# A change to a kernel

A Trainium2 kernel in Tile. Each change is traced through the code before it is run; then its result is given, and at the end why.

## The inputs

From the reference program:

~~~python
D_MODEL = 1024
BATCH = 1
SEQ = 512
DEPTH = 2
RET_HEADS = 4
RET_DK = 128
RET_DV = 128
RET_CHUNK = 128
RET_THETA = 10000.0
DIL_HEADS = 8
DIL_DH = 64
DIL_PATTERNS = ((128, 1), (512, 4), (2048, 16))
DIL_BLOCK = 128
ROPE_THETA = 500000.0
ROT_DIM = DIL_DH // 4
GLA_HEADS = 4
GLA_DK = (D_MODEL // 2) // GLA_HEADS
GLA_DV = D_MODEL // GLA_HEADS
GLA_LOWRANK = 16
GLA_TAU = 16.0
GLA_CHUNK = 64
FFN_HIDDEN = 2816
EPS = 1e-6
EVEN_SIZES = (RET_HEADS * RET_DK, RET_HEADS * RET_DK, RET_HEADS * RET_DV, RET_HEADS * RET_DV,
              DIL_HEADS * DIL_DH, DIL_HEADS * DIL_DH, DIL_HEADS * DIL_DH)
EVEN_IN = sum(EVEN_SIZES)
EVEN_MIX = RET_HEADS * RET_DV + DIL_HEADS * DIL_DH
GLA_SIZES = (GLA_HEADS * GLA_DK, GLA_HEADS * GLA_DK, GLA_HEADS * GLA_DV, GLA_HEADS * GLA_DV, GLA_LOWRANK)
GLA_IN = sum(GLA_SIZES)
GLA_MIX = GLA_HEADS * GLA_DV
kernel_name = "hybrid_retention_dilated_gla_macaron"
_drawn_inputs = setup_inputs
def setup_inputs(seed: int = 0) -> dict:
    key = jax.random.key(seed)
    ks = jax.random.split(key, 24)
    n_even = (DEPTH + 1) // 2
    n_odd = DEPTH // 2
    f32 = jnp.float32
    def w(k, shape, fan_in):
        return jax.random.normal(k, shape, f32) * (fan_in ** -0.5)
    def gain(k, shape):
        return 1.0 + 0.05 * jax.random.normal(k, shape, f32)
    return {
        "x": jax.random.normal(ks[0], (BATCH, SEQ, D_MODEL), f32),
        "ffn_pre_norm": gain(ks[1], (DEPTH, D_MODEL)),
        "ffn_pre_w_gate": w(ks[2], (DEPTH, D_MODEL, FFN_HIDDEN), D_MODEL),
        "ffn_pre_w_up": w(ks[3], (DEPTH, D_MODEL, FFN_HIDDEN), D_MODEL),
        "ffn_pre_w_down": w(ks[4], (DEPTH, FFN_HIDDEN, D_MODEL), FFN_HIDDEN),
        "mix_norm": gain(ks[5], (DEPTH, D_MODEL)),
        "ab_w_in": w(ks[6], (n_even, D_MODEL, EVEN_IN), D_MODEL),
        "ab_w_out": w(ks[7], (n_even, EVEN_MIX, D_MODEL), EVEN_MIX),
        "gla_w_in": w(ks[8], (n_odd, D_MODEL, GLA_IN), D_MODEL),
        "gla_w_a2": w(ks[9], (n_odd, GLA_LOWRANK, GLA_HEADS * GLA_DK), GLA_LOWRANK),
        "gla_b_a": 0.1 * jax.random.normal(ks[10], (n_odd, GLA_HEADS * GLA_DK), f32),
        "gla_w_out": w(ks[11], (n_odd, GLA_MIX, D_MODEL), GLA_MIX),
        "ffn_post_norm": gain(ks[12], (DEPTH, D_MODEL)),
        "ffn_post_w_gate": w(ks[13], (DEPTH, D_MODEL, FFN_HIDDEN), D_MODEL),
        "ffn_post_w_up": w(ks[14], (DEPTH, D_MODEL, FFN_HIDDEN), D_MODEL),
        "ffn_post_w_down": w(ks[15], (DEPTH, FFN_HIDDEN, D_MODEL), FFN_HIDDEN),
        "final_norm": gain(ks[16], (D_MODEL,)),
    }
def setup_inputs(seed=0):
    import zlib
    import numpy as np
    out = dict(_drawn_inputs(seed))
    spreads = {}
    factors = {'gla_b_a': 2.693}
    for name, (base, spread) in spreads.items():
        noise = np.random.default_rng([zlib.crc32(name.encode()), seed]).standard_normal(out[name].shape)
        drawn = base * np.exp(spread * noise) if base else spread * noise
        out[name] = __import__('jax').numpy.asarray(drawn.astype(out[name].dtype))
    for name, factor in factors.items():
        out[name] = (out[name] * factor).astype(out[name].dtype)
    return out
~~~

## The kernel

This version passes the check below. Parts that the changes do not touch are left out, as marked.

~~~python
import math
from contextlib import ExitStack, contextmanager
import numpy as np
import concourse.bacc as bacc
import concourse.bass as bass
import concourse.tile as tile
from concourse import mybir
from concourse._compat import with_exitstack
from concourse.bass_utils import run_bass_kernel_spmd
F32 = mybir.dt.float32
F32R = mybir.dt.float32r
AF = mybir.ActivationFunctionType
ALU = mybir.AluOpType
AX = mybir.AxisListType
PSUM = bass.MemoryType.PSUM
P = 128
T = 512
NT = T // P
D = 1024
KD = D // P
FF = 2816
KF = FF // P
EPS = 1e-6
WC = 1024
LOOK = 3
AHEAD, SUMS = 4, 6
HELD = 4
PASS3 = 0.65
H = T // 2
HEAD = 2
GROUPS = ((0, 1), (2, 3), (4, 5), (6, 7), (8,), (9, 10))
BLOCKS = ((2, 3), (4, 5), (6, 7), (8, 9), (10,))
XGB = 9
EVEN_GAP, ODD_GAP = 16, 96
WARM = 12
RET_HEADS, RET_DK = 4, 128
DIL_HEADS, DIL_DH = 8, 64
GLA_HEADS, GLA_DK, GLA_DV = 4, 128, 256
GLA_LOW = 16
GLA_TAU = 16.0
BIG = 1.0e30
def split2(x):
    return x.rearrange("p (a b) -> p a b", b=P)
class Trunk:
    def __init__(self, ctx, tc, a):
        self.tc, self.nc, self.a = tc, tc.nc, a
        pool = lambda name, **kw: ctx.enter_context(tc.tile_pool(name=name, **kw))
        self.const = pool("const", bufs=1)
        self.keep = pool("keep", bufs=1)
        self.xg = pool("xg", bufs=XGB)
        self.wpool = pool("wpool", bufs=4)
        self.misc = pool("misc", bufs=1)
        self.n = 0
        self.plan, self.ready, self.pending = [], [], []
    def uid(self, s):
        self.n += 1
        return f"{s}_{self.n}"
    @contextmanager
    def banks(self, **tags):
        with self.tc.tile_pool(name=self.uid("ps"), bufs=1, space=PSUM, reuse_waits="tile") as self.ps:
            self.tags = tags
            yield
    def psum(self, tag):
        return self.ps.tile([P, T], F32, tag=tag, name=self.uid(tag), bufs=self.tags[tag])
    def t2k(self, pool, tag, dtype=F32, bufs=None, shape=None):
        kw = {} if bufs is None else {"bufs": bufs}
        return pool.tile(shape or [P, T], dtype, tag=tag, name=self.uid(tag), **kw)
    def weights(self):
        while self.plan and self.room(self.plan[0][0]):
            self.ahead()
        return self.ready.pop(0)[1]
    def ahead(self):
        kind, step = self.plan.pop(0)
        self.ready.append((kind, step()))
    def room(self, kind):
        n = sum(k == kind for k, _ in self.ready)
        return n <= LOOK if kind == "w" else n < AHEAD and len(self.ready) < AHEAD + 2
    def load_w(self, src, cols):
        nc = self.nc
        raw = self.t2k(self.wpool, "wraw", shape=[P, WC], bufs=2)
        nc.sync.dma_start(out=raw[:, :cols], in_=src)
        return self.cut(self.wpool, "w", raw, cols, WC)
    def cut(self, pool, tag, raw, cols, width, bufs=None):
        nc = self.nc
        hi = self.t2k(pool, tag + "hi", F32R, bufs, shape=[P, width])
        lo = self.t2k(pool, tag + "lo", F32R, bufs, shape=[P, width])
        self.halved = nc.scalar.copy(out=hi[:, :cols], in_=raw[:, :cols]).ins
        nc.vector.tensor_tensor(out=lo[:, :cols], in0=raw[:, :cols], in1=hi[:, :cols].bitcast(F32), op=ALU.subtract)
        return hi, lo
    def classic(self, src, cols):
        return "w", lambda: self.load_w(src, cols)
    def block_plan(self, src):
# ... lines 93 to 95 left out
        def high(key, x):
            if not self.spaced:
                self.spaced = True
                self.t2k(self.fpool, "space", bufs=1, shape=[P, 16])
            hi = self.t2k(self.fpool, "shi", F32R, SUMS, shape=[P, T])
            nc.scalar.copy(out=hi, in_=x)
            st[key] = (hi, x)
        def low(key):
            hi, x = st[key]
            lo = self.t2k(self.fpool, "slo", F32R, SUMS, shape=[P, T])
            nc.vector.tensor_tensor(out=lo, in0=x, in1=hi.bitcast(F32), op=ALU.subtract)
            return hi, lo
        def add(out, a, b):
            nc.vector.tensor_tensor(out=out, in0=a, in1=b, op=ALU.add)
        def c0():
# ... lines 111 to 122 left out
        def s1():
            high("s2", st["raw"][:, q[0]])
            return low("s1")
        def s2():
            raw = st["raw"]
            high("s3", st["s3"])
            add(raw[:, q[1]], raw[:, q[1]], raw[:, q[0]])
            return low("s2")
        def s3():
            high("a22", st["raw"][:, q[3]])
            return low("s3")
        def a22():
            high("s4", st["raw"][:, q[1]])
            return low("a22")
        def s4():
            return low("s4")
        return [("w", c0), ("s", s1), ("s", s2), ("s", s3), ("s", a22), ("s", s4)]
    def hook(self):
        if self.pending:
            with self.tc.issue_after(self.last):
                self.pending.pop(0)()
    def fill(self, filler, us):
        while us > 0:
            t = next(filler, None)
            if t is None:
                return
            us -= t
    def weave(self, main, filler):
        for us in main:
            self.fill(filler, us)
    def halves(self, pool, tag, src, bufs):
        nc = self.nc
        hi = self.t2k(pool, tag + "h", F32R, bufs)
        lo = self.t2k(pool, tag + "l", F32R, bufs)
        nc.scalar.copy(out=hi, in_=src)
        nc.vector.tensor_tensor(out=lo, in0=src, in1=hi.bitcast(F32), op=ALU.subtract)
        return hi, lo
    def mm3(self, out, w, x, first, last):
        mm = self.nc.tensor.matmul
        mm(out, lhsT=w[0], rhs=x[0], start=first, stop=False)
        mm(out, lhsT=w[0], rhs=x[1], start=False, stop=False)
        self.last = mm(out, lhsT=w[1], rhs=x[0], start=False, stop=last).ins
    def setup(self):
        nc, a = self.nc, self.a
        self.ones = self.const.tile([P, P], F32, name="ones")
        nc.vector.memset(self.ones, 1.0)
        self.ones_r = self.const.tile([P, P], F32R, name="ones_r")
        nc.vector.tensor_copy(out=self.ones_r, in_=self.ones)
        self.mhalf = self.const.tile([P, 8], F32, name="mhalf")
        nc.vector.memset(self.mhalf, -0.5)
        nc.scalar.copy(out=self.t2k(self.misc, "warm", shape=[P, 8]), in_=self.mhalf)
        flat = self.t2k(self.misc, "diag", F32R, bufs=1)
        nc.vector.tensor_copy(out=split2(flat), in_=self.ones.unsqueeze(1).broadcast_to([P, NT, P]))
        with self.banks(sc=1):
            ps = self.psum("sc")
            for _ in range(WARM):
                nc.tensor.matmul(ps, lhsT=self.ones_r, rhs=flat, start=True, stop=True)
        self.gain = self.const.tile([P, 7 * KD], F32, name="gain")
        nc.scalar.dma_start(out=self.gain, in_=a["gains"])
        self.ident = self.const.tile([P, P], F32, name="ident")
        nc.scalar.dma_start(out=self.ident, in_=a["ident"])
        self.x = [self.keep.tile([P, T], F32, name=f"x{k}", tag=f"x{k}") for k in range(KD)]
        self.h = []
        for k in range(KD):
            nc.sync.dma_start(out=self.x[k], in_=a["x"][:, k, :])
            self.scaled(k, 0)
            if k == 0:
                self.ahead()
        for _ in range(2):
            self.ahead()
        with self.tc.tile_pool(name="start", bufs=1, reuse_waits="tile") as pool:
            parts = []
            with self.tc.issue_after(self.halved):
                for k in range(KD):
                    sq = self.t2k(pool, f"sq{k}")
                    nc.scalar.activation(out=sq, in_=self.x[k], func=AF.Square)
                    if k == 0:
                        parts.append(sq)
                    else:
                        nc.vector.tensor_tensor(out=parts[0], in0=parts[0], in1=sq, op=ALU.add)
        self.pending = [lambda: None] * 4 + [lambda: self.stats_cols(parts), self.stats_rows]
    def scaled(self, k, idx):
        nc = self.nc
        g = self.gain[:, idx * KD + k: idx * KD + k + 1]
        hi = self.t2k(self.xg, "xgh", F32R)
        lo = self.t2k(self.xg, "xgl", F32R)
        nc.scalar.activation(out=hi, in_=self.x[k], func=AF.Copy, scale=g)
        nc.vector.scalar_tensor_tensor(out=lo, in0=self.x[k], scalar=g, in1=hi.bitcast(F32), op0=ALU.mult, op1=ALU.subtract)
        if k == 0:
            self.h = []
        self.h.append((hi, lo))
    def prep(self, k, idx):
        self.scaled(k, idx)
        self.squares(k)
    def squares(self, k):
        nc = self.nc
        sq = self.t2k(self.misc, "sqa") if k == 0 else self.t2k(self.misc, "sq", bufs=2)
        nc.scalar.activation(out=sq, in_=self.x[k], func=AF.Square)
        if k == 0:
            self.sqacc = sq
            return
        nc.gpsimd.tensor_tensor(out=self.sqacc, in0=self.sqacc, in1=sq, op=ALU.add)
        if k == KD - 1:
            acc = self.sqacc
            self.pending = [lambda: None, lambda: self.stats_cols([acc]), self.stats_rows]
    def rstd_cols(self, cols, parts, n, out, nt=NT):
        nc = self.nc
        for t in range(nt):
            for i, p in enumerate(parts):
                nc.tensor.matmul(cols[:, t:t + 1], lhsT=p[:, t * P:(t + 1) * P], rhs=self.ones[:, 0:1],
                                 start=i == 0, stop=i == len(parts) - 1)
        v = self.t2k(self.misc, "var", bufs=2, shape=[P, NT])
        nc.vector.tensor_scalar(out=v[:, :nt], in0=cols[:, 0:nt], scalar1=1.0 / n, scalar2=EPS, op0=ALU.mult, op1=ALU.add)
        nc.gpsimd.tensor_tensor(out=out[:, :nt], in0=v[:, :nt], in1=self.mhalf[:, 0:nt], op=ALU.pow)
    def rows(self, cols, tag, nt=NT, second=None):
        nc = self.nc
        ps = self.psum(tag)
        half = self.t2k(self.misc, "colh", F32R, bufs=2, shape=[P, 2, NT])
        ident = self.ident.unsqueeze(1).broadcast_to([P, nt, P])
        nc.vector.tensor_copy(out=half[:, 0, :nt], in_=cols[:, :nt])
        nc.vector.tensor_tensor(out=half[:, 1, :nt], in0=cols[:, :nt], in1=half[:, 0, :nt].bitcast(F32), op=ALU.subtract)
        for i in range(2):
            diag = second if i and second is not None else self.t2k(self.misc, "diag", F32R, bufs=1)
            nc.vector.tensor_tensor(out=split2(diag[:, :nt * P]), in0=ident, in1=half[:, i, :nt].bitcast(F32).unsqueeze(2).broadcast_to([P, nt, P]),
                                    op=ALU.mult)
            nc.tensor.matmul(ps[:, :nt * P], lhsT=self.ones_r, rhs=diag[:, :nt * P], start=i == 0, stop=i == 1)
        return ps
    def stats_cols(self, parts):
        self.rcol = self.t2k(self.misc, "rcol", bufs=2, shape=[P, NT])
        self.rstd_cols(self.psum("sc"), parts, D, self.rcol)
    def stats_rows(self):
        ps = self.rows(self.rcol, "sc")
        self.rrow = self.t2k(self.misc, "rrow", bufs=1)
        self.nc.scalar.copy(out=self.rrow, in_=ps)
    def proj_steps(self, done):
        w = self.weights()
        ps = self.psum("pj")
        for k in range(KD):
            s = slice(k * P, (k + 1) * P)
            self.mm3(ps, (w[0][:, s], w[1][:, s]), self.h[k], k == 0, k == KD - 1)
            if k < KD - 1:
                yield PASS3
        done(ps)
        yield PASS3
    def proj_t(self):
        out = []
        for k, _ in enumerate(self.proj_steps(out.append)):
            if k % (KD // 2) == KD // 2 - 1:
                self.hook()
        return out[0]
    def proj_n_steps(self, tags, done):
        ps = [self.psum(t) for t in tags]
        per = WC // T
        for c in range(KD // per):
            w = self.weights()
            for t in range(NT):
                ts = slice(t * P, (t + 1) * P)
                for i in range(per):
                    k = c * per + i
                    s = slice(i * T, (i + 1) * T)
                    hi, lo = self.h[k]
                    self.mm3(ps[t], (hi[:, ts], lo[:, ts]), (w[0][:, s], w[1][:, s]), k == 0, k == KD - 1)
                if c == KD // per - 1:
                    done(t, ps[t])
                yield per * PASS3
    def out_steps(self, order, early, tags, idx):
        nc = self.nc
        first = []
        for d in range(KD):
            w = self.weights()
            ps = self.psum(tags[d % len(tags)])
            first.append((d, w, ps))
            ks = order[:early] if d < HELD else order
            for i, k in enumerate(ks):
                s = slice(k * P, (k + 1) * P)
                self.mm3(ps, (w[0][:, s], w[1][:, s]), self.cat[k], i == 0, i == KD - 1)
                if d < HELD:
                    yield PASS3
            if d < HELD - 1:
                continue
            for e, w, ps in first:
                for i, k in enumerate(order[early:] if e < HELD else []):
                    s = slice(k * P, (k + 1) * P)
                    self.mm3(ps, (w[0][:, s], w[1][:, s]), self.cat[k], False, early + i == KD - 1)
                nc.vector.tensor_tensor(out=self.x[e], in0=ps, in1=self.x[e], op=ALU.add)
                self.scaled(e, idx)
                self.squares(e)
            first = []
    def moving(self, g):
        nc = self.nc
        for k in range(KD // 2):
# ... lines 314 to 331 left out
            yield
    def product(self, out, w, at, slot, first):
        ts = slice(slot * H, (slot + 1) * H)
        mm = self.nc.tensor.matmul
        for k in range(KD // 2):
            s = slice(at + k * P, at + (k + 1) * P)
            hi, lo = (x[:, ts] for x in self.hs[k])
            mm(out, lhsT=w[0][:, s], rhs=hi, start=first and k == 0, stop=False, skip_group_check=True)
            mm(out, lhsT=w[0][:, s], rhs=lo, start=False, stop=False, skip_group_check=True)
            self.last = mm(out, lhsT=w[1][:, s], rhs=hi, start=False, stop=k == KD // 2 - 1, skip_group_check=True).ins
    def block(self, fill):
        nc = self.nc
        a, b = self.psum("pj"), self.psum("pj")
        part = self.t2k(self.fpool, "part", bufs=2, shape=[P, 3 * H])
# ... lines 346 to 361 left out
        return a, part
    def keep_act(self, sg):
        for i in range(2):
            hi = self.t2k(self.xg, "xgh", F32R)
            lo = self.t2k(self.xg, "xgl", F32R)
            x = sg[:, i * T:(i + 1) * T]
            nc = self.nc
            nc.scalar.copy(out=hi, in_=x)
            nc.vector.tensor_tensor(out=lo, in0=x, in1=hi.bitcast(F32), op=ALU.subtract)
            self.act.append((hi, lo))
    def ffn(self, f, nxt):
        nc, tc = self.nc, self.tc
        gi = (0, 2, 3, 5)[f]
        with tc.tile_pool(name=self.uid("ffn"), bufs=1, reuse_waits="tile") as self.fpool, self.banks(pj=7, sc=1):
            self.act, self.hs, self.spaced = [], [], False
            new_sg = lambda: self.t2k(self.fpool, "sg", bufs=2, shape=[P, 2 * T])
            def glu(g, u, out):
                us = self.t2k(self.fpool, "part", bufs=2, shape=[P, 3 * H])[:, :T]
                nc.vector.tensor_tensor(out=out, in0=g, in1=self.rrow, op=ALU.mult)
                nc.scalar.activation(out=out, in_=out, func=AF.Silu)
                nc.vector.tensor_tensor(out=us, in0=u, in1=self.rrow, op=ALU.mult)
                nc.vector.tensor_tensor(out=out, in0=us, in1=out, op=ALU.mult)
            held, heads = [], []
            build = self.moving(gi)
            def head():
                n, g, u = held.pop(0)
                if n % 2 == 0:
                    heads.append(self.t2k(self.fpool, "head", shape=[P, 2 * T], bufs=1) if n == 0 else new_sg())
                glu(g, u, heads[-1][:, n % 2 * T:(n % 2 + 1) * T])
            last = None
            for p in range(4 * HEAD):
                ps = self.proj_t()
                if p % 2:
                    held.append((p // 2, last, ps))
                last = ps
                if p >= 2:
                    next(build, None)
                if p >= 3 and p % 2:
                    head()
            head()
            for sg in heads:
                self.keep_act(sg)
            for before, group in zip(GROUPS, BLOCKS):
                calls = 4 * len(group)
                order = [KD * (i + 1) // calls - KD * i // calls for i in range(calls)]
                tiles = iter(range(KD))
                share = iter(order)
                def fill():
                    for _ in range(next(share)):
                        self.down_tile(next(tiles), before, False, nxt)
                for p in group:
                    sg = new_sg()
                    a, c = self.block(fill)
                    nc.scalar.activation(out=sg[:, :T], in_=c[:, :T], func=AF.Silu)
                    nc.scalar.activation(out=sg[:, T:T + H], in_=a[:, :H], func=AF.Silu, scale=-1.0)
                    nc.scalar.activation(out=sg[:, T + H:], in_=c[:, T:], func=AF.Silu, scale=-1.0)
                    a, c = self.block(fill)
                    neg = dict(scalar=-1.0, op0=ALU.mult, op1=ALU.mult)
                    nc.vector.tensor_tensor(out=sg[:, :T], in0=c[:, :T], in1=sg[:, :T], op=ALU.mult)
                    nc.vector.scalar_tensor_tensor(out=sg[:, T:T + H], in0=a[:, :H], in1=sg[:, T:T + H], **neg)
                    nc.vector.scalar_tensor_tensor(out=sg[:, T + H:], in0=c[:, T:], in1=sg[:, T + H:], **neg)
                    self.keep_act(sg)
            self.last_group(GROUPS[-1], nxt)
    def down_mm(self, ps, w, at, acts, ts, first, last):
        for i, (hi, lo) in enumerate(acts):
            s = slice(at + i * P, at + (i + 1) * P)
            self.mm3(ps, (w[0][:, s], w[1][:, s]), (hi[:, ts], lo[:, ts]), first and i == 0, last and i == len(acts) - 1)
    def chunk(self, d, group):
        n = 2 * len(group) * P
        per = WC // n
        if d % per == 0:
            self.dw = self.weights()
        return self.dw, d % per * n
    def down_tile(self, d, group, final, nxt):
        nc = self.nc
        w, at = self.chunk(d, group)
        ps = self.psum("pj")
        acts = self.act[2 * group[0]:2 * group[-1] + 2]
        self.down_mm(ps, w, at, acts, slice(0, T), True, True)
        nc.vector.scalar_tensor_tensor(out=self.x[d], in0=ps, scalar=0.5, in1=self.x[d], op0=ALU.mult, op1=ALU.add)
    def last_group(self, group, nxt):
        nc = self.nc
        acts = self.act[2 * group[0]:2 * group[-1] + 2]
        n, m = len(acts), len(acts) - 2
        first = []
        for d in range(KD):
            w, at = self.chunk(d, group)
            if nxt is None and d == KD - 1:
                self.pending = []
                for half in range(2):
                    self.last_half(d, w, at, acts, slice(half * T // 2, (half + 1) * T // 2))
                while self.pending:
                    self.hook()
                break
            ps = self.psum("pj")
            first.append((d, w, at, ps))
            if d < 3:
                self.down_mm(ps, w, at, acts[:m], slice(0, T), True, False)
            if d < 2:
                continue
            for e, w, at, ps in first:
                if e < 3:
                    self.down_mm(ps, w, at + m * P, acts[m:], slice(0, T), False, True)
                else:
                    self.down_mm(ps, w, at, acts, slice(0, T), True, True)
                nc.vector.scalar_tensor_tensor(out=self.x[e], in0=ps, scalar=0.5, in1=self.x[e], op0=ALU.mult, op1=ALU.add)
                if nxt is not None and e < XGB - n:
                    self.scaled(e, nxt)
                self.squares(e)
            first = []
        if nxt is not None:
            for e in range(XGB - n, KD):
                self.scaled(e, nxt)
    def last_half(self, d, w, at, acts, ts):
        nc = self.nc
        n = ts.stop - ts.start
        ps = self.psum("pj")
        self.down_mm(ps[:, :n], w, at, acts[:2], ts, True, False)
        self.hook()
        self.down_mm(ps[:, :n], w, at + 2 * P, acts[2:], ts, False, True)
        self.hook()
        x = self.x[d][:, ts]
        nc.vector.scalar_tensor_tensor(out=x, in0=ps[:, :n], scalar=0.5, in1=x, op0=ALU.mult, op1=ALU.add)
        self.hook()
        sq = self.t2k(self.misc, "sq", bufs=2)
        nc.scalar.activation(out=sq[:, :n], in_=x, func=AF.Square)
        col = self.t2k(self.misc, "rcol", bufs=2, shape=[P, NT])
        row = []
        def store(k0, k1):
            for k in range(k0, k1):
                x = self.x[k][:, ts]
                g = self.gain[:, 6 * KD + k: 6 * KD + k + 1]
                nc.vector.scalar_tensor_tensor(out=x, in0=x, scalar=g, in1=row[0][:, :n], op0=ALU.mult, op1=ALU.mult)
                (nc.sync if k % 2 else nc.scalar).dma_start(out=self.a["out"][:, k, ts], in_=x)
        def spread():
            row.append(self.rows(col, "pj", n // P, self.t2k(self.fpool, "s3", F32R, 1)))
        acc = self.sqacc[:, ts]
        cols = lambda: self.rstd_cols(self.psum("pj"), [acc, sq], D, col, n // P)
        if ts.start == 0:
            self.first_store = store
            self.pending = [cols, spread]
        else:
            first = self.first_store
            self.pending = [lambda: first(0, 4), cols, lambda: first(4, 6), spread, lambda: first(6, KD), lambda: store(0, KD)]
    def rotate(self, pool, ps, cos, sin, out, shift):
        nc = self.nc
        t = self.t2k(pool, "rot", bufs=2)
        if shift is None:
            hf = P // 2
            nc.vector.tensor_tensor(out=t[:hf], in0=ps[hf:], in1=sin[:hf], op=ALU.mult)
            nc.vector.tensor_tensor(out=t[hf:], in0=ps[:hf], in1=sin[hf:], op=ALU.mult)
        else:
            nc.vector.stream_shuffle(out=t, in_=ps, mask=shift)
            nc.vector.tensor_tensor(out=t, in0=t, in1=sin, op=ALU.mult)
        nc.vector.tensor_tensor(out=out, in0=ps, in1=cos, op=ALU.mult)
        nc.vector.tensor_tensor(out=out, in0=out, in1=t, op=ALU.add)
    def table(self, pool, tag, src, bufs, scaled):
        nc = self.nc
        t = self.t2k(pool, tag, bufs=bufs)
        nc.scalar.dma_start(out=t, in_=src)
        if scaled:
            nc.vector.tensor_tensor(out=t, in0=t, in1=self.rrow, op=ALU.mult)
        return t
    def centered(self, pool, ps, t, width):
        nc = self.nc
        nh = T // width
        v = self.t2k(pool, "v", bufs=self.vbufs)
        nc.scalar.activation(out=v, in_=ps, func=AF.Copy, scale=self.rcol[:, t:t + 1])
        vv = v.rearrange("p (h e) -> p h e", h=nh)
        mu = self.t2k(self.misc, "mu", bufs=2, shape=[P, nh])
        nc.vector.tensor_reduce(out=mu, in_=vv, axis=AX.X, op=ALU.add)
        nc.vector.tensor_scalar(out=mu, in0=mu, scalar1=1.0 / width, scalar2=None, op0=ALU.mult)
        nc.vector.tensor_tensor(out=vv, in0=vv, in1=mu.unsqueeze(2).broadcast_to([P, nh, width]), op=ALU.subtract)
        return v
    def norm_steps(self, pool, outs, gates, cat, sq_tag, sq_bufs):
        nc = self.nc
        sqs = []
        for o in outs:
            s = self.t2k(pool, sq_tag, bufs=sq_bufs)
            nc.scalar.activation(out=s, in_=o, func=AF.Square)
            sqs.append(s)
        for s in sqs[1:]:
            nc.vector.tensor_tensor(out=sqs[0], in0=sqs[0], in1=s, op=ALU.add)
        yield 1.5
        col = self.t2k(self.misc, "hcol", bufs=2, shape=[P, NT])
        self.rstd_cols(self.psum("sc"), sqs[:1], P * len(outs), col)
        yield 5.5
        row = self.rows(col, "sc")
        for o, g, c in zip(outs, gates, cat):
            g = g()
            nc.vector.tensor_tensor(out=g, in0=row, in1=g, op=ALU.mult)
            nc.vector.tensor_tensor(out=g, in0=o, in1=g, op=ALU.mult)
            self.cat[c] = self.halves(pool, "cat", g, KD)
        yield 3.0
    def gate(self, pool, ps):
        nc = self.nc
        g = self.t2k(pool, "gate", bufs=self.gbufs)
        nc.vector.tensor_tensor(out=g, in0=ps, in1=self.rrow, op=ALU.mult)
        nc.scalar.activation(out=g, in_=g, func=AF.Silu)
        return g
    def mixer_even(self, nxt):
        nc, tc, a = self.nc, self.tc, self.a
        self.cat = [None] * KD
        self.vbufs, self.gbufs = 8, 3
        swap = list(range(8, 16)) + list(range(8)) + list(range(16, 32))
        with tc.tile_pool(name="even", bufs=1, reuse_waits="tile") as pool, self.banks(pj=4, sc=2, tp=1, o=1):
            pool.tile([P, EVEN_GAP], F32, name=self.uid("gap"), tag="gap")
            mask = pool.tile([P, 10 * P], F32, name="mask", tag="mask")
            nc.scalar.dma_start(out=mask, in_=a["dil_mask"])
            dqk, rqk, gates, dv, rv = [], [], [], [], []
            tables = {}
            def turned(to, kind, shift):
                def done(ps):
                    hi = self.t2k(pool, "qkh", F32R, 6)
                    lo = self.t2k(pool, "qkl", F32R, 6)
                    t = self.t2k(pool, "turn", bufs=1)
                    self.rotate(pool, ps, *tables[kind], t, shift)
                    nc.scalar.copy(out=hi, in_=t)
                    nc.vector.tensor_tensor(out=lo, in0=t, in1=hi.bitcast(F32), op=ALU.subtract)
                    to.append((hi, lo))
                return done
            def load_tables(kind):
                tables[kind] = [self.table(pool, n, a[f"{kind}_{n}"], 2, True) for n in ("cos", "sin")]
            def dv_done(t, ps):
                vt = self.t2k(pool, "v", bufs=self.vbufs)
                nc.scalar.activation(out=vt, in_=ps, func=AF.Copy, scale=self.rcol[:, t:t + 1])
                dv.append(vt)
            self.used, room = {"qk": 0, "gate": 0}, {"qk": 6, "gate": self.gbufs}
            def space(of, made):
                while len(made) - self.used[of] >= room[of]:
                    yield None
            def filler():
                for _ in range(4):
                    yield from space("qk", dqk)
                    yield from self.proj_steps(turned(dqk, "dil", swap))
                load_tables("ret")
                yield from self.proj_n_steps(["pj"] * NT, lambda t, ps: rv.append(self.centered(pool, ps, t, P)))
                for _ in range(4):
                    yield from space("qk", dqk + rqk)
                    yield from self.proj_steps(turned(rqk, "ret", None))
                for h in range(RET_HEADS):
                    yield from space("gate", gates)
                    yield from self.proj_steps(lambda ps: gates.append(self.gate(pool, ps)))
                    if h < 2:
                        for _ in range(2):
                            yield from space("qk", dqk + rqk)
                            yield from self.proj_steps(turned(rqk, "ret", None))
            more = filler()
            def need(to, n):
                while len(to) < n:
                    assert next(more) is not None
            held = [self.proj_t() for _ in range(3)]
# ... lines 614 to 616 left out
            turned(dqk, "dil", swap)(self.proj_t())
            for _ in self.proj_n_steps(["pj"] * NT, dv_done):
                pass
            self.weave(self.dilated(pool, dqk, dv, mask, need), more)
# ... lines 621 to 623 left out
            out = self.out_steps([4, 5, 6, 7, 0, 1, 2, 3], KD - 1, ["pj"], nxt)
# ... lines 625 to 627 left out
    def dilated(self, pool, qk, v, mask, need):
        nc = self.nc
        items = [(pair, half, t) for pair in range(DIL_HEADS // 2) for half in range(2) for t in range(NT)]
        live, after = {}, []
# ... lines 632 to 652 left out
        def turn(pair, half, t):
            n = (t + 1) * P
            p = live.pop((pair, half, t))
            tp = self.psum("tp")
            for j in range(t + 1):
                nc.tensor.transpose(out=tp[:, j * P:(j + 1) * P], in_=p[:, j * P:(j + 1) * P], identity=self.ident)
            pt = self.t2k(pool, "pt", bufs=3)
            nc.scalar.copy(out=pt[:, :n], in_=tp[:, :n])
            live[pair, half, t] = pt
# ... lines 662 to 679 left out
        def join(pair):
            on = live.pop(pair)
            tp = self.psum("tp")
            for t in range(NT):
                s = slice(t * P, (t + 1) * P)
                nc.tensor.transpose(out=tp[:, s], in_=on[:, s], identity=self.ident)
            self.cat[RET_HEADS + pair] = self.halves(pool, "cat", tp, KD)
        for i in range(len(items) + 3):
            if i < len(items):
                scores(*items[i])
                yield 0.6
            if 0 <= i - 1 < len(items):
                turn(*items[i - 1])
                yield 0.6
            if after:
                join(after.pop())
            if 0 <= i - 2 < len(items):
                values(*items[i - 2])
                yield 0.6
    def retention(self, pool, qk, v, gates, need, more):
        nc = self.nc
        def head(h, o):
            dec = self.table(pool, "dec", self.a["ret_decay"][h], 2, False)
            need(qk, 2 * h + 2)
            q, k = qk[2 * h:2 * h + 2]
            held = None
            for j in range(NT + 1):
                now = held
                if j < NT:
                    n = T - j * P
                    sc = self.psum("sc")
                    self.mm3(sc[:, :n], [x[:, j * P:(j + 1) * P] for x in k], [x[:, j * P:] for x in q], True, True)
                    s = self.t2k(pool, "p", bufs=3)
                    nc.vector.tensor_tensor(out=s[:, :n], in0=sc[:, :n], in1=dec[:, :n], op=ALU.mult)
                    held = j, n, s
                    if j == NT - 1:
                        self.used["qk"] += 2
                    yield 1.3
                if now:
                    i, n, s = now
                    nc.tensor.matmul(o[:, i * P:], lhsT=v[i][:, h * P:(h + 1) * P], rhs=s[:, :n], start=i == 0, stop=i == NT - 1)
                    yield 0.7
        def gate(h):
            need(gates, h + 1)
            self.used["gate"] += 1
            return gates[h]
        norm = iter(())
        for h in range(RET_HEADS):
            o = self.psum("o" if h % 2 == 0 else "tp")
            for us in head(h, o):
                self.fill(more, us)
                self.fill(more, next(norm, 0.0))
            self.weave(norm, more)
            norm = self.norm_steps(pool, [o], [lambda h=h: gate(h)], [h], "pt", 3)
        return norm
    def mixer_odd(self, nxt):
        nc, tc, a = self.nc, self.tc, self.a
        self.cat = [None] * KD
        self.vbufs, self.gbufs = 8, 6
        with tc.tile_pool(name="odd", bufs=1, reuse_waits="tile") as pool, self.banks(pj=3, sc=3, o=2):
            pool.tile([P, ODD_GAP], F32, name=self.uid("gap"), tag="gap")
            cum = pool.tile([P, P], F32, name="cum", tag="cum")
            nc.scalar.dma_start(out=cum, in_=a["gla_cum"])
            tri = pool.tile([P, T], F32, name="tri", tag="tri")
            nc.scalar.dma_start(out=tri, in_=a["gla_tri"])
            wa = pool.tile([GLA_LOW + 1, T], F32, name="wa", tag="wa")
            nc.scalar.dma_start(out=wa, in_=a["w_a2"])
            low = pool.tile([GLA_LOW + 1, T], F32, name="low", tag="low")
            nc.vector.memset(low, 1.0)
            v, gates, qk, ex2 = [[], []], [], [], []
            ps = self.proj_t()
            held = [self.proj_t(), self.proj_t()]
            nc.vector.tensor_tensor(out=low[:GLA_LOW], in0=ps[:GLA_LOW], in1=self.rrow[:GLA_LOW], op=ALU.mult)
            logs = pool.tile([P, NT, T], F32, name="la", tag="la")
            la = [logs[:, t, :] for t in range(NT)]
            zs = [self.psum(t) for t in ("sc", "sc", "sc", "o")]
            for t in range(NT):
                nc.tensor.matmul(zs[t], lhsT=low[:, t * P:(t + 1) * P], rhs=wa, start=True, stop=True)
                nc.scalar.activation(out=la[t], in_=zs[t], func=AF.Abs)
            gates += [self.gate(pool, ps) for ps in held]
            nc.scalar.activation(out=logs, in_=logs, func=AF.Exp, scale=-1.0)
            nc.scalar.activation(out=logs, in_=logs, func=AF.Ln, bias=1.0)
            def v_steps(half):
                return self.proj_n_steps(["pj", "pj", "pj", "o"], lambda t, ps: v[half].append(self.centered(pool, ps, t, GLA_DV)))
            def cums(h):
                b = self.psum("sc")
                for c in range(NT):
                    nc.tensor.matmul(b[:, c * P:(c + 1) * P], lhsT=la[c][:, h * P:(h + 1) * P], rhs=cum, start=True, stop=True)
                e1 = self.t2k(pool, "e1", bufs=2)
                e2 = self.t2k(pool, "e2", bufs=2)
                nc.scalar.activation(out=e1, in_=b, func=AF.Exp)
                nc.scalar.activation(out=e2, in_=b, func=AF.Exp, scale=-1.0)
                mid, end = slice(P // 2 - 1, T, P), slice(P - 1, T, P)
                nc.vector.tensor_copy(out=ex[:, h, 0, :], in_=e1[:, mid])
# ... lines 774 to 776 left out
                nc.vector.memset(e2[:, mid], 1.0)
                nc.vector.scalar_tensor_tensor(out=e1, in0=e1, scalar=GLA_DK ** -0.5, in1=self.rrow, op0=ALU.mult, op1=ALU.mult)
                nc.vector.tensor_tensor(out=e2, in0=e2, in1=self.rrow, op=ALU.mult)
                ex2.append((e1, e2))
            def apply(h, i):
                def done(ps):
                    e = ex2[h][i]
                    nc.vector.tensor_tensor(out=e, in0=ps, in1=e, op=ALU.mult)
                    qk.append(e)
                return done
            for _ in v_steps(0):
                pass
            for t in range(NT):
                nc.vector.scalar_tensor_tensor(out=la[t], in0=zs[t], scalar=0.0, in1=la[t], op0=ALU.min, op1=ALU.subtract)
            ex = pool.tile([P, GLA_HEADS, 3, NT], F32, name="ex", tag="ex")
            more = v_steps(1)
# ... lines 793 to 799 left out
            def filler(h):
                cums(h)
                for i in range(2):
                    yield from self.proj_steps(apply(h, i))
                for i in range(2):
                    yield from self.proj_steps(lambda ps: gates.append(self.gate(pool, ps)))
            out = self.out_steps(list(range(KD)), KD - 2, ["pj", "pj", "pj", "sc"], nxt)
# ... lines 807 to 812 left out
    def gla(self, pool, h, q, k, v, ex, tri, gates):
        nc = self.nc
        hf = P // 2
        sc = self.psum("sc")
# ... lines 817 to 824 left out
        s3, c3, t3 = split2(st), split2(sc), split2(tri)
        nc.gpsimd.memset(s3[hf:, :, :hf], 0.0)
        kn = self.t2k(pool, "kn", bufs=2)
        nc.scalar.copy(out=kn[:, :T - P], in_=kt[:, :T - P])
# ... lines 829 to 831 left out
        outs = [self.psum("o"), self.psum("o")]
        state = None
        for c in range(NT):
            if c < NT - 1:
                kv = self.psum("sc")
                nc.tensor.matmul(kv[:, :GLA_DV], lhsT=kn[:, sl[c]], rhs=v[c], start=True, stop=True)
                new = self.t2k(pool, "state", bufs=2, shape=[P, GLA_DV])
                nc.vector.tensor_scalar(out=new, in0=kv[:, :GLA_DV], scalar1=ex[:, 1, c:c + 1], scalar2=None, op0=ALU.mult)
                if c:
                    nc.vector.scalar_tensor_tensor(out=new, in0=state, scalar=ex[:, 2, c:c + 1], in1=new, op0=ALU.mult, op1=ALU.add)
                state = new
                sp = self.t2k(pool, "sp", bufs=2, shape=[P, GLA_DV])
                nc.vector.tensor_scalar(out=sp, in0=state, scalar1=ex[:, 0, c + 1:c + 2], scalar2=None, op0=ALU.mult)
            if c:
                for i, o in enumerate(outs):
                    e = slice(i * P, (i + 1) * P)
                    nc.tensor.matmul(o[:, sl[c]], lhsT=before[:, e], rhs=q[:, sl[c]], start=False, stop=True)
            if c < NT - 1:
                before = sp
                for i, o in enumerate(outs):
                    e = slice(i * P, (i + 1) * P)
                    if c == 0:
                        nc.tensor.matmul(o[:, sl[0]], lhsT=v[0][:, e], rhs=st[:, sl[0]], start=True, stop=True)
                    nc.tensor.matmul(o[:, sl[c + 1]], lhsT=v[c + 1][:, e], rhs=st[:, sl[c + 1]], start=True, stop=False)
                yield 1.3
        yield from self.norm_steps(pool, outs, [lambda i=i: gates[2 * h + i] for i in range(2)], [2 * h, 2 * h + 1], "osq", 2)
    def run(self):
        a = self.a
        one = self.classic
        tiles = lambda w: [one(w[i], WC) for i in range(w.shape[0])]
        def ffn(f):
            for n in range(2 * HEAD):
                self.plan.extend(one(a["w_gu"][f, n, i], WC) for i in range(2))
            chunks = []
            for g, group in enumerate(GROUPS):
                chunks.append([one(a[f"w_down{g}"][f, c], WC) for c in range(a[f"w_down{g}"].shape[1])])
            for g, group in enumerate(BLOCKS):
                for b in range(2 * len(group)):
                    steps = self.block_plan(a["w_blk"][f, group[b // 2] - HEAD, b % 2])
                    self.plan += steps[:4] + [chunks[g].pop(0)] + steps[4:]
            self.plan += chunks[-1]
        ffn(0)
        qk = lambda n, j, m: [one(a[n][j], WC), one(a[n][j + m], WC)]
        self.plan += qk("w_dqk", 0, 4) + qk("w_dqk", 1, 4) + tiles(a["w_dv"]) + qk("w_dqk", 2, 4) + qk("w_dqk", 3, 4)
        self.plan += tiles(a["w_rv"]) + qk("w_rqk", 0, 4) + qk("w_rqk", 1, 4)
        for h in range(RET_HEADS):
            self.plan += [one(a["w_rg"][h], WC)] + (qk("w_rqk", h + 2, 4) if h < 2 else [])
        self.plan += tiles(a["w_eo"])
        ffn(1)
        ffn(2)
        self.plan += [one(a["w_low"], WC)] + tiles(a["w_gr"])[:2] + tiles(a["w_gv"][0]) + tiles(a["w_gv"][1]) + qk("w_gqk", 0, 4)
        for h in range(1, GLA_HEADS):
            self.plan += qk("w_gqk", h, 4) + tiles(a["w_gr"])[2 * h:2 * h + 2]
        self.plan += tiles(a["w_go"])
        ffn(3)
        self.setup()
        self.ffn(0, 1)
        self.mixer_even(2)
        self.ffn(1, 3)
        self.ffn(2, 4)
        self.mixer_odd(5)
        self.ffn(3, None)
@with_exitstack
def trunk_kernel(ctx: ExitStack, tc: tile.TileContext, a):
    Trunk(ctx, tc, a).run()
def constants():
    f32 = np.float32
    pos = np.arange(T, dtype=f32)
    def angles(freq):
        ang = (pos[None, :] * freq.astype(f32)[:, None]).astype(f32).astype(np.float64)
        return np.cos(ang), np.sin(ang)
    lin = np.linspace(0.0, 1.0, RET_DK // 2, dtype=f32).astype(np.float64)
    c, s = angles(10000.0 ** -lin)
    ret_cos, ret_sin = np.concatenate([c, c]), np.concatenate([-s, s])
    rot = DIL_DH // 4
    ex = (np.arange(0, rot, 2, dtype=f32) / rot).astype(np.float64)
    c, s = angles(500000.0 ** -ex)
    dil_cos, dil_sin = np.ones((P, T)), np.zeros((P, T))
    for r in (0, DIL_DH):
# ... lines 911 to 923 left out
    tri = np.tile(j[:, None] <= j[None, :], (1, NT))
# ... lines 925 to 929 left out
    def tiles(w):
        k, n = w.shape
        return w.reshape(k // P, P, n // P, P).transpose(2, 1, 0, 3).reshape(n // P, P, k)
    def wide(w):
        return w.reshape(KD // 2, 2, P, T).transpose(0, 2, 1, 3).reshape(KD // 2, P, 2 * T)
# ... lines 935 to 941 left out
    def blocks(w):
        t = tiles(w)[2 * HEAD:]
        return np.concatenate([t[0::2], t[1::2]], axis=2)
# ... lines 945 to 964 left out
def kernel(**inputs):
# ... lines 966 to 968 left out
    for name, v in arrays.items():
        feeds[f"in_{name}"] = v
        a[name] = nc.dram_tensor(f"in_{name}", v.shape, mybir.dt.from_np(v.dtype), kind="ExternalInput").ap()
    a["out"] = nc.dram_tensor("out", (P, KD, T), F32, kind="ExternalOutput").ap()
# ... lines 973 to 978 left out
~~~

## The check

Each version is built for the chip and then run in the instruction-level simulator with its race detector on. The run must end, and the outputs must be finite and agree with the reference within bounds. A version can fail by a data race, a semaphore race, a deadlock, NaN or inf, wrong values, a read of memory that it has not written, or a refusal by the build. The simulator fills memory that was never written with NaN and refuses most reads of bytes that still belong to an earlier tile. Tile gives a tile its slot at its first write; tiles of one tag take their slots in the order in which the code first writes them, while other ready work may be reordered; a deadlock over slots is found when the kernel is built.

## Change 1, to the kernel above

~~~diff
--- before.py
+++ after.py
@@ -195,12 +195,12 @@
             with self.tc.issue_after(self.halved):
                 for k in range(KD):
                     sq = self.t2k(pool, f"sq{k}")
-                    nc.scalar.activation(out=sq, in_=self.x[k], func=AF.Square)
+                    nc.scalar.activation(out=sq, in_=self.x[k], func=AF.Square, scale=D ** -0.5)
                     if k == 0:
                         parts.append(sq)
                     else:
                         nc.vector.tensor_tensor(out=parts[0], in0=parts[0], in1=sq, op=ALU.add)
-        self.pending = [lambda: None] * 4 + [lambda: self.stats_cols(parts), self.stats_rows]
+            self.pending = [lambda: None] * 4 + self.stats(parts[0])
     def scaled(self, k, idx):
         nc = self.nc
         g = self.gain[:, idx * KD + k: idx * KD + k + 1]
@@ -214,17 +214,17 @@
     def prep(self, k, idx):
         self.scaled(k, idx)
         self.squares(k)
-    def squares(self, k):
+    def squares(self, k, scale=D ** -0.5):
         nc = self.nc
         sq = self.t2k(self.misc, "sqa") if k == 0 else self.t2k(self.misc, "sq", bufs=2)
-        nc.scalar.activation(out=sq, in_=self.x[k], func=AF.Square)
+        nc.scalar.activation(out=sq, in_=self.x[k], func=AF.Square, scale=scale)
         if k == 0:
             self.sqacc = sq
             return
         nc.gpsimd.tensor_tensor(out=self.sqacc, in0=self.sqacc, in1=sq, op=ALU.add)
         if k == KD - 1:
             acc = self.sqacc
-            self.pending = [lambda: None, lambda: self.stats_cols([acc]), self.stats_rows]
+            self.pending = self.stats(acc) if self.rows_only else [lambda: None, lambda: self.stats_cols([acc]), self.stats_rows]
     def rstd_cols(self, cols, parts, n, out, nt=NT):
         nc = self.nc
         for t in range(nt):
@@ -232,7 +232,7 @@
                 nc.tensor.matmul(cols[:, t:t + 1], lhsT=p[:, t * P:(t + 1) * P], rhs=self.ones[:, 0:1],
                                  start=i == 0, stop=i == len(parts) - 1)
         v = self.t2k(self.misc, "var", bufs=2, shape=[P, NT])
-        nc.vector.tensor_scalar(out=v[:, :nt], in0=cols[:, 0:nt], scalar1=1.0 / n, scalar2=EPS, op0=ALU.mult, op1=ALU.add)
+        nc.vector.tensor_scalar(out=v[:, :nt], in0=cols[:, 0:nt], scalar1=n, scalar2=EPS, op0=ALU.mult, op1=ALU.add)
         nc.gpsimd.tensor_tensor(out=out[:, :nt], in0=v[:, :nt], in1=self.mhalf[:, 0:nt], op=ALU.pow)
     def rows(self, cols, tag, nt=NT, second=None):
         nc = self.nc
@@ -249,11 +249,31 @@
         return ps
     def stats_cols(self, parts):
         self.rcol = self.t2k(self.misc, "rcol", bufs=2, shape=[P, NT])
-        self.rstd_cols(self.psum("sc"), parts, D, self.rcol)
+        self.rstd_cols(self.psum("sc"), parts, 1.0, self.rcol)
     def stats_rows(self):
         ps = self.rows(self.rcol, "sc")
         self.rrow = self.t2k(self.misc, "rrow", bufs=1)
         self.nc.scalar.copy(out=self.rrow, in_=ps)
+    def halved_sum(self, sq, hi, n, pool, tag, bufs):
+        nc = self.nc
+        lo = self.t2k(pool, tag, F32R, bufs)
+        nc.scalar.copy(out=hi[:, :n], in_=sq[:, :n])
+        nc.vector.tensor_tensor(out=lo[:, :n], in0=sq[:, :n], in1=hi[:, :n].bitcast(F32), op=ALU.subtract)
+        return hi, lo
+    def rstd_rows(self, ps, parts, out):
+        nc = self.nc
+        parts = [x for p in parts for x in p]
+        for i, x in enumerate(parts):
+            nc.tensor.matmul(ps, lhsT=self.ones_r, rhs=x, start=i == 0, stop=i == len(parts) - 1)
+        nc.vector.tensor_scalar(out=out, in0=ps, scalar1=EPS, scalar2=-0.5, op0=ALU.add, op1=ALU.mult)
+    def stats(self, acc):
+        parts = []
+        def first():
+            parts.append(self.halved_sum(acc, self.t2k(self.misc, "diag", F32R, bufs=1), T, self.misc, "sq", 2))
+        def second():
+            self.rrow = self.t2k(self.misc, "rrow", bufs=1)
+            self.rstd_rows(self.psum("sc"), parts, self.rrow)
+        return [first, second]
     def proj_steps(self, done):
         w = self.weights()
         ps = self.psum("pj")
@@ -484,8 +504,7 @@
         nc.vector.scalar_tensor_tensor(out=x, in0=ps[:, :n], scalar=0.5, in1=x, op0=ALU.mult, op1=ALU.add)
         self.hook()
         sq = self.t2k(self.misc, "sq", bufs=2)
-        nc.scalar.activation(out=sq[:, :n], in_=x, func=AF.Square)
-        col = self.t2k(self.misc, "rcol", bufs=2, shape=[P, NT])
+        nc.scalar.activation(out=sq[:, :n], in_=x, func=AF.Square, scale=D ** -0.5)
         row = []
         def store(k0, k1):
             for k in range(k0, k1):
@@ -493,16 +512,20 @@
                 g = self.gain[:, 6 * KD + k: 6 * KD + k + 1]
                 nc.vector.scalar_tensor_tensor(out=x, in0=x, scalar=g, in1=row[0][:, :n], op0=ALU.mult, op1=ALU.mult)
                 (nc.sync if k % 2 else nc.scalar).dma_start(out=self.a["out"][:, k, ts], in_=x)
+        part = []
+        def halve():
+            if ts.start == 0:
+                self.acc = self.halved_sum(self.sqacc, self.t2k(self.misc, "diag", F32R, bufs=1), T, self.fpool, "head", 1)
+            part.extend(self.halved_sum(sq, self.t2k(self.fpool, "s3", F32R, 1), n, self.fpool, "sg", 2))
         def spread():
-            row.append(self.rows(col, "pj", n // P, self.t2k(self.fpool, "s3", F32R, 1)))
-        acc = self.sqacc[:, ts]
-        cols = lambda: self.rstd_cols(self.psum("pj"), [acc, sq], D, col, n // P)
+            row.append(self.t2k(self.fpool, "part", bufs=2))
+            self.rstd_rows(self.psum("pj")[:, :n], [[x[:, ts] for x in self.acc], [x[:, :n] for x in part]], row[0][:, :n])
         if ts.start == 0:
             self.first_store = store
-            self.pending = [cols, spread]
+            self.pending = [halve, spread]
         else:
             first = self.first_store
-            self.pending = [lambda: first(0, 4), cols, lambda: first(4, 6), spread, lambda: first(6, KD), lambda: store(0, KD)]
+            self.pending = [halve, lambda: first(0, 3), spread, lambda: first(3, KD), lambda: store(0, KD)]
     def rotate(self, pool, ps, cos, sin, out, shift):
         nc = self.nc
         t = self.t2k(pool, "rot", bufs=2)
@@ -538,15 +561,15 @@
         sqs = []
         for o in outs:
             s = self.t2k(pool, sq_tag, bufs=sq_bufs)
-            nc.scalar.activation(out=s, in_=o, func=AF.Square)
+            nc.scalar.activation(out=s, in_=o, func=AF.Square, scale=(P * len(outs)) ** -0.5)
             sqs.append(s)
         for s in sqs[1:]:
             nc.vector.tensor_tensor(out=sqs[0], in0=sqs[0], in1=s, op=ALU.add)
-        yield 1.5
-        col = self.t2k(self.misc, "hcol", bufs=2, shape=[P, NT])
-        self.rstd_cols(self.psum("sc"), sqs[:1], P * len(outs), col)
-        yield 5.5
-        row = self.rows(col, "sc")
+        part = self.halved_sum(sqs[0], self.t2k(self.misc, "diag", F32R, bufs=1), T, pool, sq_tag, sq_bufs)
+        yield 3.0
+        row = sqs[0]
+        self.rstd_rows(self.psum("sc"), [part], row)
+        yield 4.0
         for o, g, c in zip(outs, gates, cat):
             g = g()
             nc.vector.tensor_tensor(out=g, in0=row, in1=g, op=ALU.mult)
@@ -885,10 +908,14 @@
         self.plan += tiles(a["w_go"])
         ffn(3)
         self.setup()
+        self.rows_only = False
         self.ffn(0, 1)
+        self.rows_only = True
         self.mixer_even(2)
         self.ffn(1, 3)
+        self.rows_only = False
         self.ffn(2, 4)
+        self.rows_only = True
         self.mixer_odd(5)
         self.ffn(3, None)
 @with_exitstack
~~~

### Trace

1. The diff, in order.
- `setup`: Square gains `scale=D ** -0.5`; pending now runs `self.stats(parts[0])`, reading `sq0` of pool `start`.
- `squares`: same scale; `rows_only` chooses between `stats` and the old pair.
- `rstd_cols`: `scalar1=n`; `stats_cols` passes 1.0.
- New `halved_sum` (hi into a given tile, lo into a given tag), `rstd_rows` (ones matmuls into PSUM, then one vector op), `stats` (tags `diag`, `sq`, `rrow`, PSUM `sc`).
- `last_half`: `halve` and a new `spread`; tags `diag`, `head`, `s3`, `sg`, `part`, PSUM `pj`; pending lists reordered.
- `norm_steps`: scaled Square, `halved_sum` into `diag` and `sq_tag`, `rstd_rows` into `sqs[0]`; `hcol` and `rows` removed.
- `run`: sets `rows_only` around the layers.

2. Scale. Is the mean taken once? Square of `x * D**-0.5` is x²/1024, and the sum over 8 tiles and 128 partitions is the mean. `rstd_cols` then multiplies by 1.0 and adds EPS, so the column path still gives (mean+eps)^-0.5 through the gpsimd `pow` with `mhalf`. In `norm_steps`, `(P * len(outs)) ** -0.5` gives o²/128 or o²/256, matching the old `P * len(outs)`. Correct.

3. `rstd_rows`. The matmuls with `self.ones_r` (128x128 of ones) as lhsT put the column sum over all partitions into every row of `ps`. With hi first (`start=True`) and lo last (`stop=True`), `ps` holds the mean m. For `last_half` there are four operands, accumulated in one group. One PSUM input and one SBUF output are legal for VectorE. So far m is right.

4. What is written to `out`? The line is `nc.vector.tensor_scalar(out=out, in0=ps, scalar1=EPS, scalar2=-0.5, op0=ALU.add, op1=ALU.mult)`. That is (m + EPS) * -0.5. The removed path formed (m + EPS) raised to -0.5, with `op=ALU.pow` against `mhalf`. Does a later line take a root? In `stats`, `out` is `self.rrow`, used directly as the multiplier in `glu`; in `norm_steps` `row = sqs[0]` multiplies the gate; in `last_half` `row[0]` multiplies x before the store. None does. For m = 1 the factor is -0.5 instead of 1. The normalisation is wrong on every schedule.

5. Which rows take it? `setup` (ffn 0), `squares` when `rows_only` is True (end of `mixer_even`, ffn 1, and `mixer_odd`), every `norm_steps`, and the final norm. After ffn 0 and ffn 2 the column path runs, so both mixers get a right `rcol` and `rrow`.

6. Do the values stay finite? Follow magnitudes. ffn 0: m≈1, factor -0.5, gate and up ≈0.5 rms, so x moves by under 0.1. `mixer_even` starts correctly normalised: q, k, v entries ≈1.

7. Retention. `dec[:, :n]` starts at column 0 of the same tile for every j, so the decay knows a query row only relative to its block j and cannot carry a normaliser per query row; the lines that fill it are left out. With the customary decays near 1-2^-5 to 1-2^-8 and a 128^-0.5 score scale, mean o² per head is about 16, 32, 64 and 125. The true norm would bring o to 1; now o is multiplied by -8 to -62, giving roughly 32 to 700. After gates of rms ≈0.6, the 1024-row output projection leaves x at rms about 100.

8. ffn 1: m≈1e4, `rrow`≈-5e3, so gate and up are ≈5e5. Their product is ≈2e11 and halved through `w_down` leaves x≈1e11. Squares are ≈1e22, still finite.

9. ffn 2: `stats` gives `rrow`≈-5e21. Gate and up are ≈5e32 each, finite. `nc.vector.tensor_tensor(out=out, in0=us, in1=out, op=ALU.mult)` forms about 1e65, above the fp32 limit 3.4e38: inf. Then `keep_act` subtracts hi from x, inf minus inf, NaN. How firm is this? The growth from ffn 1's input x0 to ffn 2's gate is about (0.09·x0⁶)³/2, which passes 1.8e19 at x0≈18. The estimate of 100 leaves margin, and one token or channel is enough. If the unseen decay were scaled so that o is near 1, the run would stay finite and simply wrong.

10. Other places. Does the `osq` tag with 2 buffers block? `sqs[0]` and `sqs[1]` fill both; the add reads `sqs[1]` last, freeing it for lo, while `sqs[0]` remains live as `row`. Slots come from a free pool, so lo takes the freed one. `pt` with 3 has a spare.

11. `diag` with one buffer: hi is written in one hook and last read by the matmul of the next, and `rows` takes its own `diag` afterwards. In `last_half`, `self.acc` holds `diag` and `head` over both halves; `rows` is no longer called there, so nothing else asks for that slot. `heads[0]` was consumed by `keep_act` long before.

12. `last_half` hooks: for half 1 the first hook runs half 0's `halve`, the second its `spread`, the third finds pending empty. Then `pending` is replaced, so nothing is dropped. `self.acc` is set before half 1's `spread`. `s3` is free after half 0's matmuls. `part` has two slots for two rows. `first(0, 3)` then `first(3, KD)` covers all eight tiles once. These close.

13. `sq0` read after pool `start` closes: the old `stats_cols(parts)` hook read the same tile at the same hook position, and Tile makes the release depend on all accessors, `halved_sum` included. `lo` in tag `sq` of `misc` is consumed by the following hook's matmul, before the next `squares` rewrites it.

14. Weighing. Certain on every schedule: `op1=ALU.mult` where a power of -0.5 is needed. No slot, race or legality fault was found ahead of it. The question is only whether the error stays finite; a cubic response per norm through retention, ffn 1 and ffn 2 should overflow fp32 in ffn 2's `glu`. The forecast is inf or NaN on the way, with finite wrong values as the alternative should the unseen decay scale be small.

Verdict before the run: it produces NaN or inf (chance of passing: 2 in 100).

### Result

The version produced NaN or inf.

~~~text
NonfiniteError: sg_1658_9501 has 13038 nonfinite elements, 13.262939453125%
~~~

## Trying a fix

Step 4 found it: `rstd_rows` multiplies by -0.5 where the power is due. The message's `sg_1658_9501` is a tile of tag `sg` in `ffn`, not the `glu` output; its 13038 nonfinite elements, 13.262939453125%, are the overflow downstream of that factor.

~~~diff
--- before.py
+++ after.py
@@ -266,5 +266,5 @@
         for i, x in enumerate(parts):
             nc.tensor.matmul(ps, lhsT=self.ones_r, rhs=x, start=i == 0, stop=i == len(parts) - 1)
-        nc.vector.tensor_scalar(out=out, in0=ps, scalar1=EPS, scalar2=-0.5, op0=ALU.add, op1=ALU.mult)
+        nc.vector.tensor_scalar(out=out, in0=ps, scalar1=EPS, scalar2=-0.5, op0=ALU.add, op1=ALU.pow)
     def stats(self, acc):
         parts = []
~~~

The one line serves `stats`, `norm_steps` and `last_half`, so all three get (mean + EPS) to the power -0.5. No tile, slot or matmul changes. The new risk is that this power runs on VectorE with an immediate exponent, where the kernel so far used GpSimd with `mhalf`. A hidden slot fault is unlikely, since the failing version was built and ran into an `ffn`; a late fault in `last_half` remains possible. Chance of passing: 91 in 100.

The patched version was refused by the build.

~~~text
DOES NOT COMPILE: (TensorScalarPtr: I-301)Source Kernel "kernel:"File "kernel.py",line 268 [INTERNAL_ERROR] [NCC_IXCG864] ISA check failed
 6# 0x000055C0D964059B in bin/walrus_driver
[cut]
~~~

### A second try, on top of the first

The first cause, a missing root, stands untested, but the patch fell short: the build refuses it before anything runs. The message, cut at its end, names `TensorScalarPtr`, line 268 and `NCC_IXCG864`, a failed ISA check; that is likely the patched line, since `op1=ALU.pow` on `nc.vector` is what the patch added and the kernel's only earlier power is on `nc.gpsimd`. The old path computes mean plus EPS on VectorE into SBUF, then `nc.gpsimd.tensor_tensor` with `mhalf`. The Trainium skill's PSUM page says that GpSimd cannot access PSUM, so `ps` cannot be its input. The repair keeps the add on VectorE, which evacuates `ps` into `out`, and takes the power from `out` in place. `mhalf` has eight columns, so they are broadcast over each 128-wide group, as `rows` does with `half`.

~~~diff
--- before.py
+++ after.py
@@ -266,5 +266,8 @@
         for i, x in enumerate(parts):
             nc.tensor.matmul(ps, lhsT=self.ones_r, rhs=x, start=i == 0, stop=i == len(parts) - 1)
-        nc.vector.tensor_scalar(out=out, in0=ps, scalar1=EPS, scalar2=-0.5, op0=ALU.add, op1=ALU.pow)
+        nc.vector.tensor_scalar(out=out, in0=ps, scalar1=EPS, scalar2=None, op0=ALU.add)
+        o3 = split2(out)
+        nt = o3.shape[1]
+        nc.gpsimd.tensor_tensor(out=o3, in0=o3, in1=self.mhalf[:, 0:nt].unsqueeze(2).broadcast_to([P, nt, P]), op=ALU.pow)
     def stats(self, acc):
         parts = []
~~~

Both instructions have forms that the passing kernel uses: an add into SBUF on VectorE, a tensor power on GpSimd, and a broadcast second input. `nt` is 4 for full rows and 2 in `last_half`, both within the eight columns of `mhalf`. No tile is added. The risks are the refusal of this broadcast on GpSimd, or a fault in the rest of the change that the build error hid; both look smaller than the evidence for the repair. Chance of passing: 86 in 100.

The patched version passed the check.

The patched version passed, so the root was the missing piece and GpSimd accepts the broadcast exponent; it was not run on a chip. The patch cures the fault in all three callers and keeps the change, giving up only the single VectorE instruction for add and power. The first try's "not the `glu` output" is unproven by the tag alone: `glu` also fills an `sg` tile from `new_sg()` at `n` = 2. The "likely" of line 268 can go: counted from the hunk, it is that line.

## Why change 1 failed

The rule comes from the code: a mean square must pass through a power of -0.5 before it multiplies a row, and no caller of `rstd_rows` takes a root itself. Before the change, `rstd_cols` took it with `op=ALU.pow` on GpSimd, and `rows` only spread the finished value.

The refused first patch adds a second rule, from the build: this `nc.vector.tensor_scalar`, with `ps` as input and `ALU.pow` as second op, fails the ISA check. The failing version was built with the same instruction and the same `ps` input but `ALU.mult`, so it is the op that the build refuses here. In the patch that passed, GpSimd takes the power after VectorE has brought the data into SBUF, since GpSimd cannot read PSUM.

The VectorE ALU is fp32 by the Trainium skill's VectorE page, so a chip would compute the same wrong factor from the failing version (not run).

The trace in hindsight. The forecast was right, and step 4 decided it. Step 9, "forms about 1e65", and step 14, "overflow fp32 in ffn 2's `glu`", likely misplace the first overflow. In the message, 13038 at 13.262939453125% means 98304 elements, which is 128 by 768. `glu` fills slices of 512 columns and the block loop reads 512 or 256 columns of an `sg` tile at a time, while `moving`, whose body is left out, reads three of the four 256-column parts of an `sg` tile at once. The growth recounts: about 0.088 times x0 to the sixth, and x0 near 18. Step 7's magnitudes rested on the left-out decay, a guess. The result settles step 14's doubt: the values did not stay finite. Steps 10 to 13 found no second fault, and the patched version, which keeps those tiles and hooks, passed.

To carry over. When a change replaces one way of forming a reciprocal square root by another, write out what the new op pair computes for m = 1 and m = 100, and find the line that takes the root. Then follow a wrong factor through the following layers to see whether it stays finite. Before restoring the root, check that the engine chosen for it accepts that op and can read that memory.
